# A change to a kernel

A Trainium2 kernel in raw Bass. Each change is traced through the code before it is run; then its result is given, and at the end why.

## The inputs

From the reference program:

~~~python
D_MODEL = 1024
BATCH = 1
SEQ = 1024
DEPTH = 1
CHUNK = 64
BLOCK_Q = 128
N_BRANCH = 4
HEAD_DIM = 64
BRANCH_HEADS = 4
BRANCH_WIDTH = BRANCH_HEADS * HEAD_DIM
LRU_WIDTH = BRANCH_WIDTH
LRU_BLOCKS = BRANCH_HEADS
LRU_BLOCK = LRU_WIDTH // LRU_BLOCKS
LRU_C = 8.0
CONV_W = 4
SB_HEADS = BRANCH_HEADS
SB_WIDTH = BRANCH_WIDTH
GDN_HEADS = BRANCH_HEADS
GDN_WIDTH = BRANCH_WIDTH
RW_HEADS = BRANCH_HEADS
RW_WIDTH = BRANCH_WIDTH
W_LORA = 32
A_LORA = 32
G_LORA = 64
RW_LN_EPS = 64e-5
FFN_DIM = 2816
FFN_CONV_W = 3
EPS = 1e-6
LRU_IN = (LRU_WIDTH, LRU_WIDTH)
SB_IN = (SB_WIDTH, SB_WIDTH, SB_WIDTH)
GDN_IN = (GDN_WIDTH, GDN_WIDTH, GDN_WIDTH, GDN_WIDTH, GDN_HEADS, GDN_HEADS)
RW_IN = (RW_WIDTH, RW_WIDTH, RW_WIDTH, W_LORA, A_LORA, G_LORA)
MIXER_IN = (sum(LRU_IN), sum(SB_IN), sum(GDN_IN), sum(RW_IN))
IN_DIM = sum(MIXER_IN)
kernel_name = "hybrid_gated_parallel_mixer_trunk"
~~~

The reference program's inputs, by name, type and shape:

~~~text
x: float32 [1, 1024, 1024]
c: float32 [1, 1024]
norm1_g: float32 [1, 1024]
norm2_g: float32 [1, 1024]
final_g: float32 [1024]
w_ada: float32 [1, 1024, 6144]
b_ada: float32 [1, 6144]
w_in: float32 [1, 1024, 3208]
lru_conv_w: float32 [1, 4, 256]
lru_conv_b: float32 [1, 256]
lru_w_r: float32 [1, 4, 64, 64]
lru_b_r: float32 [1, 256]
lru_w_i: float32 [1, 4, 64, 64]
lru_b_i: float32 [1, 256]
lru_lambda: float32 [1, 256]
gdn_conv_w: float32 [1, 4, 768]
gdn_a_log: float32 [1, 4]
gdn_dt_bias: float32 [1, 4]
gdn_norm_g: float32 [1, 64]
rw_mu: float32 [1, 896]
rw_w0: float32 [1, 256]
rw_w_up: float32 [1, 32, 256]
rw_a0: float32 [1, 256]
rw_a_up: float32 [1, 32, 256]
rw_g_up: float32 [1, 64, 256]
rw_k_k: float32 [1, 256]
rw_k_a: float32 [1, 256]
rw_r_k: float32 [1, 4, 64]
rw_ln_g: float32 [1, 256]
rw_ln_b: float32 [1, 256]
w_branch: float32 [1, 4, 256, 1024]
w_gate: float32 [1, 4, 1024, 1024]
b_gate: float32 [1, 4, 1024]
w_out: float32 [1, 1024, 1024]
ffn_w_gate: float32 [1, 1024, 2816]
ffn_w_up: float32 [1, 1024, 2816]
ffn_conv_w: float32 [1, 3, 2816]
ffn_w_down: float32 [1, 2816, 1024]
~~~

## The kernel

This version passes the check below. Parts that the changes do not touch are left out, as marked.

~~~python
from contextlib import ExitStack
import numpy as np
import concourse.bass as bass
from concourse import mybir
F32 = mybir.dt.float32
F32R = mybir.dt.float32r
ALU = mybir.AluOpType
ACT = mybir.ActivationFunctionType
P = 128
D = 1024
S = 1024
KT = D // P
HALF = 512
NB = S // P
EPS = 1e-6
RW_LN_EPS = 64e-5
HEAD = 64
CHUNK = 64
W_COLS = 10 * P
FFN = 2816
FT = FFN // P
GT = 4
NG = FT // GT
UG = 2 * GT + 4
U_MIX, U_BR, U_OUT, U_FFN = 26, 58, 62, 70
UNITS = U_FFN + 2 * FT + 4 * NG + 2
OUT_ORDER = [0, 1, 2, "gate", 3, 4, "up", 5, 6, 7]
OUT_POS = {m: U_OUT + p for p, m in enumerate(OUT_ORDER)}
FIRST_SLOT = {"gate": 2, "up": 3}
P_TILES, P_EARLY = 20, 16
RW_TILES, GDN_TILES, L_TILE = range(10, 16), range(16, 24), 24
P_ROW = {**{10 + n: n for n in range(6)}, **{16 + n: 10 + n for n in range(6)}, 22: 18, 23: 19}
LORA_ROW = [6, 7, 8, 9, 16, 17]
SB_STEPS = [(b, hd) for b in reversed(range(NB)) for hd in range(4)]
# ... lines 35 to 48 stand in the diff
                 + ["ws"] + _SUM + ["+rw_p2", "ws", "+gd_g1"] + _SUM + ["+gd_g2", "rw_m1", "gd_m", "rw_m2"]),
    "functions": (["rw_tokVA", "rw_tokBK", "rw_x", "gd_eg", "uw"]
                  + ["+rw_sq", "+rw_ex", "+rw_ex", "+rw_ex", "+rw_dec", "+gd_sq", "+gd_bb", "+rw_ln", "+rw_rn"]
                  + ["+gd_ln", "+gd_rn", "rw_y", "gd_y2", "+gd_dt", "gd_lno", "gd_rno", "rw_y2", "rw_lno", "rw_rno"]),
# ... lines 53 to 60 stand in the diff
for _group, _labels in EVENTS.items():
    ORDER[_group] = [(_l[1:], 0) for _l in _labels if _l[0] == "+"]
    for _i in range(NB):
        ORDER[_group] += [(_l[1:], _i + 1) if _l[0] == "+" else (_l, _i) for _l in _labels if _l[0] != "+" or _i < NB - 1]
PAR = {}
_n = 0
for _name, _w in (("n1", 8), ("n2", 8), ("nf", 8), ("b_ada", 48), ("lru_cw", 8), ("lru_cb", 2), ("lru_br", 2),
                  ("lru_bi", 2), ("lru_lam", 2), ("gdn_cw", 24), ("rw_mu", 7), ("rw_w0", 2), ("rw_a0", 2),
                  ("rw_kk", 2), ("rw_ka", 2), ("rw_rk", 2), ("rw_lng", 2), ("rw_lnb", 2), ("b_gate", 32),
                  ("ffn_cw", 66), ("gdn_ng", 1), ("alog", 4), ("dtb", 4)):
    PAR[_name] = slice(_n, _n + _w)
    _n += _w
NPAR = _n
MASKS = ["ident", "tri", "suffix", "bd", "past", "npast", "reset", "ones"]
M = {n: i for i, n in enumerate(MASKS)}
CHUNK_MASKS = ["tri", "strict", "nstrict", "neg", "lv1", "lv1T", "lv2", "lv4", "lv8", "lv16", "lv32", "ident"]
CM = {n: len(MASKS) * P + i * CHUNK for i, n in enumerate(CHUNK_MASKS)}
MSK_TILES = len(MASKS) + len(CHUNK_MASKS) * CHUNK // P
def mask_table():
    r = np.arange(P)[:, None]
    c = np.arange(P)[None, :]
    same = (r // CHUNK) == (c // CHUNK)
    t = {"ident": r == c, "tri": same & (c >= r), "strict": same & (c > r), "suffix": same & (r > c),
         "bd": (r // HEAD) == (c // HEAD), "ones": (r >= 0) & (c >= 0),
         "past": c < r, "npast": c >= r, "reset": (r >= 0) & (c % CHUNK != 0)}
    for s in (1, 2, 4, 8, 16, 32):
        t[f"lv{s}"] = (r // (2 * s) == c // (2 * s)) & (r % (2 * s) >= s) & (c % (2 * s) < s)
    t["lv1T"] = t["lv1"].T
    out = {k: v.astype(np.float32) for k, v in t.items()}
    out["nstrict"] = -out["strict"]
    out["neg"] = np.where(t["tri"], 0.0, -1e30).astype(np.float32)
    own = lambda m: np.where(r < CHUNK, m[:, :CHUNK], m[:, CHUNK:])
    return np.concatenate([out[n] for n in MASKS] + [own(out[n]) for n in CHUNK_MASKS], axis=1)
def program(nc, a, out):
    ctx = ExitStack()
    with ctx:
        def sb(name, shape, dt=F32):
            return ctx.enter_context(nc.sbuf_tensor(name, shape, dt))
        sems = {}
        group_of = {label.lstrip("+"): group for group, labels in EVENTS.items() for label in labels}
        emitted = {group: 0 for group in EVENTS}
        def sem(name):
            name = group_of.get(name, name)
            if name not in sems:
                sems[name] = ctx.enter_context(nc.semaphore(name))
            return sems[name]
        def done(label, i):
            group = group_of[label]
            assert (label, i) == ORDER[group][emitted[group]], (label, i, ORDER[group][emitted[group]])
            emitted[group] += 1
            return sem(label)
        def at(label, i, nth=None):
            places = [n for n, e in enumerate(ORDER[group_of[label]]) if e == (label, i)]
            return places[-1 if nth is None else nth - 1] + 1
# ... lines 115 to 128 left out
        state = sb("state", [P, 2, 2, P])
# ... lines 130 to 146 left out
        mbank = ctx.enter_context(nc.psum_tensor("mbank", [P, 4, HALF], F32))
        gb = [gbank[:, i, :] for i in range(4)]
        mb = [mbank[:, i, :] for i in range(4)]
# ... lines 150 to 177 left out
        rw = {}
        rw["r"], rw["k"], rw["v"], rw["sw"], rw["sa"] = (pblk[:, n * 256:(n + 1) * 256] for n in range(5))
        rw["gate"] = gz[:, 0:256]
        for n_ in ("gs", "gm", "ex0", "exn", "kkr", "t1", "rn"):
            rw[n_] = xroom(256)
        for n_, c_ in (("ex1", 256), ("ar", 1024), ("bm", 256), ("km", 256), ("bt", 256), ("kt", 256), ("tokVA", 512),
                       ("tokBK", 512), ("ltr", 256), ("akt", 256), ("rbt", 256), ("rkt", 256), ("T", 256), ("TT", 256),
                       ("Y", 256), ("x", 256), ("bon", 256), ("yc", 256), ("y2", 256)):
            rw[n_] = room("rw_" + n_, c_)
        rw["y"], rw["o"] = rw["x"], rw["yc"]
        xo[0] = 0
        gd = {}
        gd["acc"], gd["z"] = pblk[:, 1280:2048], gz[:, 256:512]
        for n_, c_ in (("sq", 512), ("rn", 512), ("kn", 256), ("kbq", 512), ("qd", 256), ("eg", 256), ("vb", 256), ("kbe", 256),
                       ("kd", 256), ("ltr", 256), ("qkt", 256), ("T", 256), ("TT", 256), ("Y", 256), ("dt", 256),
                       ("bb", 512), ("o", 256), ("y2", 256), ("rno", 256)):
            gd[n_] = room("gd_" + n_, c_)
        rw["bonp"] = rw["gs"]
        ars = [rw["ar"][:, 0:512], rw["ar"][:, 512:1024]]
        uw, u_all = room("uw", 512), room("u", 512)
        rw["u"], gd["u"] = u_all[:, 0:256], u_all[:, 256:512]
# ... lines 199 to 221 left out
        def _(sp):
# ... lines 223 to 252 left out
            for t in range(2):
                cols = slice(t * P, (t + 1) * P)
# ... lines 255 to 278 left out
            def block_out(i):
                sp.wait_ge(sem("gated"), i * 4 + 4)
# ... lines 281 to 300 left out
            sp.wait_ge(sem("gated"), 4 * NB)
# ... lines 302 to 332 left out
        def _(pool):
# ... lines 334 to 337 left out
            pool.memset(state[:], 0.0).then_inc(sem("zero_set"), 1)
            pool.wait_ge(sem("zero_set"), 5)
            def split(u, slot, landed, cols=KT * P, used=None, to=None):
# ... lines 341 to 348 left out
                pieces = [slice(n * w, (n + 1) * w) for n in range(4)]
# ... lines 350 to 407 left out
        def _(pe):
# ... lines 409 to 415 left out
            def gemm(bank, slot, hf, rhs_hi, rhs_lo, ks, first=0, last=None, off=0):
                last = 3 * ks if last is None else last
                for q in range(first, last):
                    k, which = divmod(q, 3)
                    w = (w_lo if which == 2 else w_hi)[:, slot, off + k * P:off + (k + 1) * P]
# ... lines 421 to 450 left out
            def in_job(j, first=0, last=None):
                u, hf = 10 + j // 2, j % 2
                if first == 0:
                    pe.wait_ge(sem("w_split"), u + 1)
                    pe.wait_ge(sem(f"gb{2 * hf}_read"), u)
                mm = gemm(2 * hf, u % 2, hf, h_hi, h_lo, KT, first, last)
# ... lines 457 to 514 left out
            def gates(i, upto):
                while at_mm[i] < upto:
                    if at_mm[i] < 120:
                        n, q = divmod(at_mm[i], 60)
                    else:
                        n, q = 2 + (at_mm[i] - 120) // 48, (at_mm[i] - 120) % 48
                    if q == 0:
                        pe.wait_ge(sem("w_split"), i * 4 + (U_MIX + 1 + n))
                    hf, q = divmod(q, 30 if n < 2 else 24)
                    job = 2 * n + hf
                    if q < 24:
                        if q == 0:
                            pe.wait_ge(sem(f"gb{2 * hf}_read"), i * 4 + (U_MIX + n))
                        step = min(upto - at_mm[i], 24 - q)
                        mm = gemm(2 * hf, n % 2, hf, h_hi, h_lo, KT, q, q + step)
                        if q + step == 24:
                            mm.then_inc(sem(f"gb{2 * hf}_full"), 1)
                    else:
                        if q == 24 and i * 4 + job == 0:
                            for nm, c_ in (("lru_hi", 2), ("lru_lo", 2), ("sb_hi", 8), ("sb_lo", 8)):
                                pe.wait_ge(sem(nm), c_)
                        elif q == 24:
                            pe.wait_ge(sem("gated"), i * 4 + job)
                        step = min(upto - at_mm[i], 30 - q)
                        mm = gemm(1, n, hf, ra[:, 4 * n:4 * n + 2], ra[:, 4 * n + 2:4 * n + 4], 2, q - 24,
                                  q - 24 + step, KT * P)
                        if q + step == 30:
                            mm.then_inc(sem("gb1_full"), 1)
                    at_mm[i] += step
            for n in range(len(SB_STEPS) + 1):
# ... lines 545 to 551 left out
                if 0 <= t < 4:
                    gates(0, FILL_TAIL[t])
# ... lines 554 to 570 left out
            gates(0, FILL_PRE[0])
# ... lines 572 to 574 left out
            gates(0, FILL_PRE[1])
# ... lines 576 to 582 left out
            def gd_sums(i):
                pe.wait_ge(sem("gd_bb"), at("gd_bb", i))
                pe.wait_ge(sem("gd_ln"), at("gd_ln", i))
                for h in range(4):
                    for c in (slice(0, 64), slice(64, 128)):
# ... lines 588 to 592 left out
            gates(0, FILL_PRE[2])
            gd_sums(0)
            for i in range(NB):
                ar_i = ars[i % 2]
                chunks = (slice(0, 64), slice(64, 128))
                def heads(bank, lhs, rhs, signal=None, off=0, first=None):
                    for h in range(4):
                        hc = slice(h * 64, h * 64 + 64)
                        for c in chunks:
                            mm = pe.matmul(mb[bank][c, off + h * 64:off + h * 64 + 64], lhs[c, hc],
                                           m_("ident")[c, c] if rhs is None else rhs[c, hc],
                                           start=True if first is None else first and h == 0, stop=True,
                                           skip_group_check=first is not None)
                    if signal:
                        mm.then_inc(done(signal, i), 1)
                def scores(b0, key, both, signal):
                    for h in range(4):
                        r, t = 64 * (h % 2), h // 2
                        for c in chunks:
                            out_ = mb[b0 + h % 2][c, 0:256].rearrange("p (w t n) -> p w t n", w=2, t=2)[:, :, t, :]
                            rhs = both[r:r + 64, t * 256:(t + 1) * 256].rearrange("p (w n) -> p w n", w=2)[:, :, c]
                            last = pe.matmul(out_, key[r:r + 64, t * P + c.start:t * P + c.stop], rhs, start=True, stop=True)
# ... lines 615 to 620 left out
                pe.wait_ge(sem("rw_ar"), at("rw_ar", i, 2))
                for t in range(2):
                    pe.transpose(mb[3][:, t * P:(t + 1) * P], rw["v"][:, t * P:(t + 1) * P], m_("ident"))
                for t in range(2):
                    last = pe.transpose(mb[3][:, (2 + t) * P:(3 + t) * P], ar_i[:, t * 256:t * 256 + P], m_("ident"))
# ... lines 626 to 630 left out
                pe.wait_ge(sem("rw_km"), at("rw_km", i))
                scores(0, rw["km"], ar_i, "rw_p6")
                pe.wait_ge(sem("rw_tl"), at("rw_tl", i))
# ... lines 634 to 636 left out
                gates(i, FILL_S1[0])
                pe.wait_ge(sem("rw_bm"), at("rw_bm", i))
                pe.wait_ge(sem("rw_tokBK"), at("rw_tokBK", i))
                scores(2, rw["bm"], ar_i, None)
                for h in range(4):
                    r, t = 64 * (h % 2), h // 2
                    for c, other in zip(chunks, chunks[::-1]):
                        last = pe.matmul(mb[2 + h % 2][other, 256 + t * 64:320 + t * 64], rw["bm"][r:r + 64, t * P + c.start:t * P + c.stop],
                                         ar_i[r:r + 64, t * 256 + c.start:t * 256 + c.stop], start=True, stop=True)
                last.then_inc(done("rw_p7", i), 1)
                pe.wait_ge(sem("rw_akt"), at("rw_akt", i, 2))
                for h in range(4):
                    r, t = 64 * (h % 2), h // 2
                    for c, other in zip(chunks, chunks[::-1]):
                        last = pe.matmul(mb[h % 2][other, t * 64:t * 64 + 64], ar_i[r:r + 64, t * 256 + c.start:t * 256 + c.stop],
                                         rw["bm"][r:r + 64, t * P + c.start:t * P + c.stop], start=True, stop=True)
                last.then_inc(done("rw_p8", i), 1)
                pe.wait_ge(sem("gd_dtm"), at("gd_dtm", i))
                pe.wait_ge(sem("rw_bonp"), at("rw_bonp", i))
                pe.matmul(gb[3][:, 0:256], m_("bd"), rw["bonp"], start=True, stop=True).then_inc(done("rw_p3", i), 1)
                gates(i, FILL_S1[1])
                pe.wait_ge(sem("rw_ltr"), at("rw_ltr", i, 3))
                heads(3, rw["akt"], rw["tokVA"], "rw_r1")
                pe.wait_ge(sem("rw_bon"), at("rw_bon", i))
                for t in range(4):
                    last = pe.matmul(gb[3][:, t * P:(t + 1) * P], gd["bb"][:, t * P:(t + 1) * P],
                                     m_("tri" if t < 2 else "ident"), start=True, stop=True)
                last.then_inc(done("gd_g3", i), 1)
                pe.wait_ge(sem("gd_kn"), at("gd_kn", i))
                pe.wait_ge(sem("rw_T"), at("rw_T", i, 1))
                for t in range(2):
                    pe.transpose(mb[1][:, t * P:(t + 1) * P], gd["kn"][:, t * P:(t + 1) * P], m_("ident"))
                for t in range(2):
                    last = pe.transpose(mb[1][:, (2 + t) * P:(3 + t) * P], gd["acc"][:, (4 + t) * P:(5 + t) * P], m_("ident"))
                last.then_inc(done("gd_g4", i), 1)
                gates(i, FILL_S1[2])
                pe.wait_ge(sem("rw_x"), at("rw_x", i))
                pe.wait_ge(sem("gd_kb"), at("gd_kb", i))
                scores(2, gd["kn"], gd["kbq"], "gd_g5")
# ... lines 676 to 681 stand in the diff
                    o_, r_ = bank[dst, hc], rhs[src, hc]
                    if s_:
                        o_, r_ = halves(o_, s_, upper), halves(r_, s_, upper)
                    return pe.matmul(o_, lhs[src, hc], r_, start=True, stop=True)
                for lv in range(5):
                    size = 2 << lv
                    wide = None if lv == 0 else size
                    pe.wait_ge(sem("gd_T"), at("gd_T", i, lv + 1))
                    for h in range(4):
                        inv_product(mb[3], gd["ltr"], gd["T"], h, c0, c0, wide)
                        inv_product(mb[0], rw["ltr"], rw["T"], h, c1, c0, wide)
                        inv_product(mb[0], rw["ltr"], rw["T"], h, c0, c1, wide)
                        mm = inv_product(mb[3], gd["ltr"], gd["T"], h, c1, c1, wide)
                    mm.then_inc(done("inv_Y", i), 1)
                    gates(i, FILL_INV[lv])
                    pe.wait_ge(sem("gd_Ym"), at("gd_Ym", i, lv + 1))
                    if lv:
                        pe.wait_ge(sem("gd_TT"), at("gd_TT", i, lv))
                    if lv < 4:
                        for h in range(4):
                            inv_product(gb[3], gd["TT"], gd["Y"], h, c0, c0, size)
                            inv_product(mb[1], rw["TT"], rw["Y"], h, c1, c0, size)
                            inv_product(mb[1], rw["TT"], rw["Y"], h, c0, c1, size)
                            mm = inv_product(gb[3], gd["TT"], gd["Y"], h, c1, c1, size)
                        mm.then_inc(done("inv_Z", i), 1)
                    for h in range(4):
                        for n_, b_ in enumerate((rw, gd)):
                            bank = mb[2][:, 256 * n_:256 * n_ + 256]
                            inv_product(bank, b_["Y"], b_["TT"], h, c0, c0, size, 1)
                            mm = inv_product(bank, b_["Y"], b_["TT"], h, c1, c1, size, 1)
# ... lines 712 to 719 stand in the diff
                            last = pe.matmul(mb[bank][r:r + 64, o_:o_ + 64], key[c, h * 64:h * 64 + 64],
                                             b_["TT"][c, h * 64:h * 64 + 64], start=True, stop=True)
                last.then_inc(done("r3", i), 1)
                gates(i, FILL_STATE[0])
                def from_state(par_):
                    R = slice(64 * par_, 64 * par_ + 64)
                    if par_:
                        pe.wait_ge(sem("gd_S"), at("gd_S", i, 4))
                    elif i:
                        pe.wait_ge(sem("gd_S"), at("gd_S", i - 1))
                    else:
                        pe.wait_ge(sem("zero_set"), 5)
                    if par_ == 0:
# ... lines 733 to 772 stand in the diff
                to_state(0)
                if i < NB - 1:
                    key_norm(i + 1)
                gates(i, FILL_STATE[2])
                from_state(1)
                if i < NB - 1:
                    gd_norm(i + 1)
                gates(i, FILL_STATE[3])
                to_state(1)
                if i < NB - 1:
                    gd_sums(i + 1)
                gates(i, FILL_STATE[4])
                pe.wait_ge(sem("rw_y"), at("rw_y", i))
                pe.wait_ge(sem("gd_S"), at("gd_S", i, 8))
                pe.matmul(mb[0][:, 0:256], m_("bd"), rw["y"], start=True, stop=True).then_inc(done("rw_m1", i), 1)
                pe.wait_ge(sem("gd_y2"), at("gd_y2", i))
                pe.matmul(mb[1][:, 0:256], m_("bd"), gd["y2"], start=True, stop=True).then_inc(done("gd_m", i), 1)
                gates(i, FILL_STATE[5])
                pe.wait_ge(sem("rw_y2"), at("rw_y2", i))
                pe.matmul(mb[0][:, 256:512], m_("bd"), rw["y2"], start=True, stop=True).then_inc(done("rw_m2", i), 1)
                gates(i, FILL_STATE[6])
            pe.wait_ge(sem("gated"), 4 * NB)
            for hf in range(2):
                pe.wait_ge(sem(f"gb{2 * hf}_read"), U_BR)
            with pe.Fori(0, 2) as i:
                for n in range(2):
                    pe.wait_ge(sem("w_split"), i * 2 + (U_BR + 1 + n))
                    for q in range(4):
                        br, bank = q % 2, 2 * (q % 2)
                        pe.wait_ge(sem("gated"), i * 8 + (4 * NB - 1 + 4 * n + q))
                        pe.wait_ge(sem("o_lo"), 1 + br)
                        for hf in range(2):
                            mm = gemm(bank + hf, n, hf, ra[:, 4 * br:4 * br + 2], ra[:, 4 * br + 2:4 * br + 4], 2, off=q * 256)
                        mm.then_inc(sem("br_full"), 1)
            def out_unit(m, slot, first):
                pe.wait_ge(sem("w_split"), OUT_POS[m] + 1)
                for hf in range(2):
                    if first:
                        pe.wait_ge(sem("gated"), 6 * NB)
                    else:
                        pe.wait_ge(sem("x1"), m * 2 + hf - 3)
                    if first and slot == 0:
# ... lines 815 to 843 left out
            def first_tile():
                for hf in range(2):
                    pe.wait_ge(sem("x1"), 2 * KT - 1 + hf)
                    for k in range(KT):
# ... lines 848 to 850 left out
                        for up, s_ in enumerate(FIRST_SLOT.values()):
# ... lines 852 to 916 left out
        def _(act):
# ... lines 918 to 977 left out
            for c in range(2):
# ... lines 979 to 981 left out
                act.activation(fa[:, 13, :], mbank[:, 0:2, :].rearrange("p b s -> p (b s)"), ACT.Sigmoid,
                               bias=pc("lru_br", c)).then_inc(sem("lru_gates"), 1)
                act.activation(fa[:, 14, :], mbank[:, 2:4, :].rearrange("p b s -> p (b s)"), ACT.Sigmoid,
# ... lines 985 to 1000 left out
            def sb_sigmoids(n):
                b, hd = SB_STEPS[n]
                keys = (b + 1) * P
                z = mbank[:, 0:2, :].rearrange("p b s -> p (b s)")[:, 0:keys]
# ... lines 1005 to 1012 left out
            def sb_copy(n):
# ... lines 1014 to 1018 left out
                act.activation(fa[:, 14 + n % 2, 0:keys], mbank[:, 2:4, :].rearrange("p b s -> p (b s)")[:, 0:keys],
# ... lines 1020 to 1096 left out
            def prep_norms(i):
                act.activation(gd["sq"], gd["acc"][:, 0:512], ACT.Square).then_inc(done("gd_sq", i), 1)
                c = slice(4 * i, 4 * i + 4)
# ... lines 1100 to 1119 left out
            for i in range(NB):
                ahead = i < NB - 1
                def gate_sig(job):
                    n, hf = divmod(job, 2)
                    act.wait_ge(sem(f"gb{2 * hf}_full"), i * 4 + (U_MIX + 1 + n))
                    if i * 4 + job:
                        act.wait_ge(sem("gated"), i * 4 + job)
# ... lines 1127 to 1136 left out
                act.activation(rw["tokVA"], mb[3], ACT.Copy).then_inc(done("rw_tokVA", i), 1)
                act.wait_ge(sem("rw_p5"), at("rw_p5", i))
                act.activation(rw["tokBK"], mb[2], ACT.Copy).then_inc(done("rw_tokBK", i), 1)
# ... lines 1140 to 1148 left out
                act.activation(uw.rearrange("p (c n) -> p c n", c=2), mbank[:, 0::3, 0:256], ACT.Copy).then_inc(done("uw", i), 1)
# ... lines 1150 to 1156 left out
                act.wait_ge(sem("rw_Yd"), at("rw_Yd", i, 2))
                act.activation(rw["y"], mb[2][:, 0:256], ACT.Copy).then_inc(done("rw_y", i), 1)
                act.wait_ge(sem("gd_Yd"), at("gd_Yd", i, 2))
# ... lines 1160 to 1193 left out
            def last_square(hf):
                c = slice(hf * HALF, (hf + 1) * HALF)
# ... lines 1196 to 1209 left out
            for n in range(2 * KT):
                hf, k = divmod(n, KT)
                c = slice(hf * HALF, (hf + 1) * HALF)
# ... lines 1213 to 1263 left out
        def _(dve):
# ... lines 1265 to 1299 left out
            def softplus(nth, y, n, out_ap):
                st = sp_t[:, :, 0:n]
                done = sem("softplus_steps")
                dve.scalar_tensor_tensor(st[:, 1, :], y, -1.0, y, ALU.mult, ALU.max).then_inc(sem("softplus_abs"), 1)
                dve.wait_ge(sem("softplus_exp"), nth)
                dve.tensor_scalar(st[:, 3, :], st[:, 2, :], 1.0, None, ALU.add).then_inc(sem("softplus_1p"), 1)
                dve.wait_ge(sem("softplus_1p"), nth)
                dve.tensor_scalar(st[:, 5, :], st[:, 3, :], 1.0, None, ALU.subtract).then_inc(done, 1)
                dve.wait_ge(done, 8 * nth - 7)
                dve.tensor_scalar(st[:, 6, :], st[:, 5, :], 0.0, None, ALU.is_equal).then_inc(done, 1)
                dve.tensor_scalar(st[:, 7, :], st[:, 5, :], 1e-8, None, ALU.max).then_inc(done, 1)
                dve.wait_ge(done, 8 * nth - 5)
                dve.reciprocal(st[:, 5, :], st[:, 7, :]).then_inc(done, 1)
                dve.wait_ge(sem("softplus_ln"), nth)
                dve.wait_ge(done, 8 * nth - 4)
                dve.tensor_tensor(st[:, 5, :], st[:, 5, :], st[:, 4, :], ALU.mult).then_inc(done, 1)
                dve.wait_ge(done, 8 * nth - 3)
                dve.tensor_tensor(st[:, 5, :], st[:, 5, :], st[:, 6, :], ALU.add).then_inc(done, 1)
                dve.wait_ge(done, 8 * nth - 2)
                dve.tensor_tensor(st[:, 5, :], st[:, 5, :], st[:, 2, :], ALU.mult).then_inc(done, 1)
                dve.wait_ge(done, 8 * nth - 1)
                dve.scalar_tensor_tensor(out_ap, y, 0.0, st[:, 5, :], ALU.max, ALU.add).then_inc(done, 1)
# ... lines 1322 to 1360 left out
            for c in range(2):
                x_, u_ = fa[:, c, :], fa[:, 12, :]
# ... lines 1363 to 1365 left out
                dve.tensor_scalar(u_, x_, pc("lru_cw", c * 4 + 3), pc("lru_cb", c), ALU.mult, ALU.add).then_inc(chain, 1)
                n += 1
                for t in range(1, 4):
                    dve.wait_ge(chain, n)
                    ins = dve.scalar_tensor_tensor(u_[:, t:], x_[:, 0:S - t], pc("lru_cw", c * 4 + 3 - t), u_[:, t:],
# ... lines 1371 to 1378 left out
                dve.tensor_tensor(fa[:, 14, :], fa[:, 14, :], u_, ALU.mult).then_inc(chain, 1)
# ... lines 1380 to 1390 left out
                dve.tensor_tensor_scan(u_, fa[:, 15, :], fa[:, 14, :], 0.0, ALU.mult, ALU.add).then_inc(sem("lru_scan"), 1)
                dve.wait_ge(sem("lru_scan"), c + 1)
                dve.wait_ge(sem("lru_gelu"), c + 1)
                dve.tensor_tensor(u_, u_, fa[:, 2 + c, :], ALU.mult).then_inc(sem("lru_o"), 1)
                dve.wait_ge(sem("lru_hi"), c + 1)
                dve.tensor_tensor(ra[:, 2 + c, :], u_, ra[:, c, :].bitcast(F32), ALU.subtract).then_inc(sem("lru_lo"), 1)
# ... lines 1397 to 1451 left out
            st = {"n": 0, "seen": 0}
            def did(ins):
                ins.then_inc(ch, 1)
                st["n"] += 1
                return st["n"]
            def after(k):
                if k > st["seen"]:
                    dve.wait_ge(ch, k)
                    st["seen"] = k
# ... lines 1461 to 1464 left out
            both = lambda b0: mbank[:, b0:b0 + 2, 0:256].rearrange("p b (w t c) -> p b w t c", w=2, t=2)
# ... lines 1466 to 1469 left out
            def prep_keys(i):
                dve.wait_ge(sem("pblk_in"), i * 16 + 16)
                dve.tensor_tensor(t2(rw["kkr"]), t2(k_), over_t(PAR["rw_kk"].start, 2), ALU.mult).then_inc(done("rw_kkr", i), 1)
                for t in range(2):
                    c = slice(t * P, (t + 1) * P)
# ... lines 1475 to 1481 left out
            def prep_bonus(i):
# ... lines 1483 to 1486 left out
                dve.tensor_tensor(t2(rw["bonp"]), t2(rw["bonp"]), over_t(PAR["rw_rk"].start, 2), ALU.mult).then_inc(done("rw_bonp", i), 1)
            def prep_decayed(i):
# ... lines 1489 to 1491 left out
                dve.tensor_tensor(ar[:, :, 1, :], t2(r_), t2(rw["ex1"]), ALU.mult).then_inc(done("rw_ar", i), 1)
                after(kk)
                dve.scalar_tensor_tensor(ar[:, :, 0, :], t2(rw["kkr"]), -1.0, t2(rw["ex0"]), ALU.mult, ALU.mult).then_inc(done("rw_ar", i), 1)
                dve.tensor_tensor(rw["km"], rw["t1"], rw["exn"], ALU.mult).then_inc(done("rw_km", i), 1)
            def prep_tails(i):
# ... lines 1497 to 1499 left out
                dve.tensor_tensor(rw["bm"], rw["bm"], rw["exn"], ALU.mult).then_inc(done("rw_bm", i), 1)
                dve.wait_ge(sem("rw_km"), at("rw_km", i))
                dve.tensor_tensor(c4(rw["kt"]), c4(rw["km"]), ends, ALU.mult).then_inc(done("rw_tl", i), 1)
                dve.wait_ge(sem("rw_bm"), at("rw_bm", i))
                dve.tensor_tensor(c4(rw["bt"]), c4(rw["bm"]), ends, ALU.mult).then_inc(done("rw_tl", i), 1)
# ... lines 1505 to 1519 left out
            for i in range(NB):
                ahead = i < NB - 1
                def gated(job):
                    n, hf = divmod(job, 2)
                    dve.wait_ge(sem(f"gb{2 * hf}_read"), i * 4 + (U_MIX + 1 + n))
                    dve.wait_ge(sem("gb1_full"), i * 4 + job + 1)
                    m_half = mix[:, hf * HALF:(hf + 1) * HALF]
                    if n == 0:
                        if hf == 0 and i:
                            dve.wait_ge(sem("block_stored"), 48 * i)
                        dve.tensor_tensor(m_half, sig, gb[1], ALU.mult).then_inc(sem("gated"), 1)
                    else:
                        k = did(dve.tensor_tensor(sig, sig, gb[1], ALU.mult))
                        after(k)
                        dve.tensor_tensor(m_half, m_half, sig, ALU.add).then_inc(sem("gated"), 1)
                def first_blocks(nm, b_, turned, signal, add):
                    T, TT = b_["T"], b_["TT"]
                    if nm == "gd":
                        did(dve.tensor_tensor(t64(TT), t64(b_["ltr"]), over4("lv1T"), ALU.mult))
                    dve.wait_ge(sem(signal), at(signal, i))
                    if nm == "rw":
                        k1 = did(dve.tensor_tensor(eo(T), turned, eo_mask("lv1"), ALU.mult))
                    else:
                        k1 = did(dve.tensor_tensor(t64(T), turned, over4("lv1"), ALU.mult))
                    after(k1)
                    k2 = did(dve.tensor_tensor(t64(TT), over4("ident"), t64(TT), ALU.add if nm == "rw" else ALU.subtract))
                    after(k2)
                    dve.tensor_tensor(t64(T), over4("ident"), t64(T), add).then_inc(done(f"{nm}_T", i), 1)
                dve.wait_ge(sem("rw_p6"), at("rw_p6", i))
                dve.tensor_tensor(eo(rw["akt"]), both(0)[:, :, 0], eo_mask("strict"), ALU.mult).then_inc(done("rw_akt", i), 1)
                dve.tensor_tensor(eo(rw["rkt"]), both(0)[:, :, 1], eo_mask("tri"), ALU.mult).then_inc(done("rw_akt", i), 1)
                dve.wait_ge(sem("rw_p7"), at("rw_p7", i))
                dve.tensor_tensor(eo(rw["ltr"]), mbank[:, 2:4, 256:384].rearrange("p b (t c) -> p b t c", t=2), eo_mask("nstrict"),
                                  ALU.mult).then_inc(done("rw_ltr", i), 1)
                dve.tensor_tensor(eo(rw["TT"]), both(2)[:, :, 0], eo_mask("lv1T"), ALU.mult).then_inc(done("rw_ltr", i), 1)
                dve.tensor_tensor(eo(rw["rbt"]), both(2)[:, :, 1], eo_mask("tri"), ALU.mult).then_inc(done("rw_ltr", i), 1)
                dve.wait_ge(sem("rw_p3"), at("rw_p3", i))
                dve.tensor_tensor(rw["bon"], gb[3][:, 0:256], v_, ALU.mult).then_inc(done("rw_bon", i), 1)
                dve.wait_ge(sem("rw_ltr"), at("rw_ltr", i, 2))
                first_blocks("rw", rw, mbank[:, 0:2, 0:P].rearrange("p b (t c) -> p b t c", t=2), "rw_p8", ALU.add)
                dve.wait_ge(sem("gd_g3"), at("gd_g3", i))
                dve.wait_ge(sem("gd_eg"), at("gd_eg", i))
                dve.tensor_tensor(kbq[:, :, 0, :], t2(gd["kn"]), t2(gb[3][:, 256:512]), ALU.mult).then_inc(done("gd_kb", i), 1)
                did(dve.tensor_tensor(t2(gd["qd"]), kbq[:, :, 1, :], t2(gd["eg"]), ALU.mult))
                dve.wait_ge(sem("gd_g4"), at("gd_g4", i))
                dve.tensor_tensor(h64(gd["vb"]), h64(mb[1][:, 256:512]), per_head(i, 1, 64), ALU.mult).then_inc(done("gd_tok", i), 1)
                dve.tensor_tensor(h64(gd["kbe"]), h64(mb[1][:, 0:256]), per_head(i, 4, 64), ALU.mult).then_inc(done("gd_tok", i), 1)
                dve.tensor_tensor(h64(gd["kd"]), h64(mb[1][:, 0:256]), per_head(i, 3, 64), ALU.mult).then_inc(sem("pblk_read"), 1)
                dve.wait_ge(sem("gd_g5"), at("gd_g5", i))
                dve.wait_ge(sem("gd_dt"), at("gd_dt", i))
                k = did(dve.tensor_tensor(eo(gd["ltr"]), both(2)[:, :, 0], eo(gd["dt"]), ALU.mult))
# ... lines 1571 to 1579 stand in the diff
                    for nm, b_, bank in (("rw", rw, 0), ("gd", gd, 3)):
                        dve.tensor_tensor(t64(b_["Y"]), t64(mb[bank][:, 0:256]), over4(f"lv{size}"), ALU.mult).then_inc(done(f"{nm}_Ym", i), 1)
                    if lv == 1 or lv == 3:
                        gated((lv + 1) // 2)
                    if lv == 2 and ahead:
                        prep_keys(i + 1)
                    if lv == 4 and ahead:
                        prep_key_scale(i + 1)
                    if lv < 4:
                        dve.wait_ge(sem("inv_Z"), at("inv_Z", i, lv + 1))
                        for nm, b_, bank in (("rw", rw, mb[1]), ("gd", gd, gb[3])):
                            T = halves(b_["T"], size, 0)
                            dve.tensor_tensor(T, T, halves(bank[:, 0:256], size, 0), ALU.subtract).then_inc(done(f"{nm}_T", i), 1)
                    dve.wait_ge(sem("inv_ZT"), at("inv_ZT", i, lv + 1))
                    for nm, b_, off in (("rw", rw, 0), ("gd", gd, 256)):
                        TT = halves(b_["TT"], size, 1)
                        dve.tensor_tensor(TT, TT, halves(mb[2][:, off:off + 256], size, 1), ALU.subtract).then_inc(done(f"{nm}_TT", i), 1)
# ... lines 1597 to 1604 stand in the diff
                        for t in range(2):
                            for r in (0, 64):
                                e_ = t * P + 64 * par_ + 63
                                decay = rw_dec[r:r + 64, i % 2, 2 * t + par_:2 * t + par_ + 1] if nm == "rw" else gd["eg"][r:r + 64, e_:e_ + 1]
                                dve.scalar_tensor_tensor(state[r:r + 64, st_, t, r:r + 64], state[r:r + 64, st_, t, r:r + 64],
                                                         decay, s_bank[r:r + 64, t * P + r:t * P + r + 64], ALU.mult,
                                                         ALU.add).then_inc(done(f"{nm}_S", i), 1)
                gated(3)
                new_values(0)
                if ahead:
                    prep_bonus(i + 1)
                dve.wait_ge(sem("rw_dec"), at("rw_dec", i))
                next_state(0)
                if ahead:
                    prep_decayed(i + 1)
                new_values(1)
                if ahead:
                    prep_tails(i + 1)
                next_state(1)
                if ahead:
                    prep_gd(i + 1)
                dve.wait_ge(sem("rw_m1"), at("rw_m1", i))
                dve.scalar_tensor_tensor(rw["yc"], mb[0][:, 0:256], -1.0 / HEAD, rw["y"], ALU.mult, ALU.add).then_inc(done("rw_yc", i), 1)
                dve.wait_ge(sem("gd_rno"), at("gd_rno", i))
                k = did(dve.scalar_tensor_tensor(gd["o"], mb[3][:, 0:256], pc("gdn_ng"), gd["rno"], ALU.mult, ALU.mult))
                after(k)
                dve.wait_ge(sem("gz_in"), i * 16 + 16)
                dve.tensor_tensor(gd["o"], gd["o"], gd["z"], ALU.mult).then_inc(done("gd_o", i), 1)
                dve.wait_ge(sem("rw_rno"), at("rw_rno", i))
                k = did(dve.tensor_tensor(rw["yc"], rw["yc"], rw["u"], ALU.mult))
                after(k)
                for t in range(2):
                    c = slice(t * P, (t + 1) * P)
                    k = did(dve.tensor_scalar(rw["yc"][:, c], rw["yc"][:, c], pc("rw_lng", t), pc("rw_lnb", t), ALU.mult, ALU.add))
                after(k)
                k = did(dve.tensor_tensor(rw["yc"], rw["yc"], rw["bon"], ALU.add))
                after(k)
                dve.tensor_tensor(rw["o"], rw["yc"], rw["gate"], ALU.mult).then_inc(done("rw_o", i), 1)
            for n in range(2):
                dve.wait_ge(sem(f"o_in{n}"), 16)
# ... lines 1645 to 1650 left out
            for m in range(KT):
                for n in range(2):
# ... lines 1653 to 1655 left out
                    dve.tensor_tensor(fa[:, 12 + s_, :], fa[:, 12 + s_, :],
                                      gbank[:, 2 * n:2 * n + 2, :].rearrange("p b s -> p (b s)"), ALU.mult).then_inc(sem("gated"), 1)
                    dve.wait_ge(sem(f"mix_in{m // 4}"), 16)
                    dve.wait_ge(sem("gated"), 4 * NB + t + 1)
# ... lines 1660 to 1670 left out
            def x1_half(m, hf):
                dve.wait_ge(sem("half_done"), 2 * m + hf + 1)
                c = slice(hf * HALF, (hf + 1) * HALF)
# ... lines 1674 to 1683 left out
            def add_last_squares(hf):
                c = slice(hf * HALF, (hf + 1) * HALF)
# ... lines 1686 to 1688 left out
            def h2_norm(n):
                hf, k = divmod(n, KT)
                c = slice(hf * HALF, (hf + 1) * HALF)
# ... lines 1692 to 1695 left out
            def h2_lo(n):
                hf, k = divmod(n, KT)
                c = slice(hf * HALF, (hf + 1) * HALF)
# ... lines 1699 to 1714 left out
            def ffn_dve(t, s_, up_half, cw):
# ... lines 1716 to 1722 left out
                for hf in range(2):
                    c = slice(hf * HALF, (hf + 1) * HALF)
# ... lines 1725 to 1729 left out
            def down_add(m, bank, count):
                dve.wait_ge(sem("half_done"), count)
                dve.scalar_tensor_tensor(fa[:, m, :], mbank[:, bank:bank + 2, :].rearrange("p b s -> p (b s)"),
# ... lines 1733 to 1750 left out
            def fin_add(m, hf):
                c = slice(hf * HALF, (hf + 1) * HALF)
# ... lines 1753 to 1755 left out
            def fin_norm(k, hf):
                c = slice(hf * HALF, (hf + 1) * HALF)
# ... lines 1758 to 1783 left out
    lru, sbw, gdn, rw = w[:, :512], w[:, 512:1280], w[:, 1280:2312], w[:, 2312:]
# ... lines 1785 to 1832 left out
~~~

## The check

Each version is built for the chip and then run in the instruction-level simulator with its race detector on. The run must end, and the outputs must be finite and agree with the reference within bounds. A version can fail by a data race, a semaphore race, a deadlock, NaN or inf, wrong values, a read of memory that it has not written, or a refusal by the build. The simulator fills memory that was never written with NaN and refuses most reads of bytes that still belong to an earlier tile.

## Change 1, to the kernel above

~~~diff
--- before.py
+++ after.py
@@ -35,14 +35,14 @@
 JOBS_AHEAD = 8
 LRU_JOBS = [range(0, 2), range(2, 5), range(5, JOBS_AHEAD)]
 FILL_TAIL, FILL_PRE = (6, 12, 18, 24), (30, 44, 50)
-FILL_S1 = (10, 22, 38, 50)
+FILL_S1 = (10, 22, 38, 43, 50)
 FILL_INV = (64, 78, 92, 106, 116)
 FILL_LAST = 122
 FILL_STATE = (130, 140, 152, 168, 184, 200, 216)
 E_HALF = float(np.exp(-0.5))
 _INV_P = ["inv_Y", "inv_Z", "inv_ZT"]
 _INV_T = ["rw_Ym", "gd_Ym", "rw_T", "gd_T", "rw_TT", "gd_TT"]
-_SUM = ["rw_s", "rw_Yd", "gd_s", "gd_Yd"]
+_SUM = ["rw_s", "gd_s", "rw_Yd", "gd_Yd"]
 EVENTS = {
     "products": (["rw_p4", "rw_p6", "rw_p5", "rw_p7", "rw_p8", "rw_p3", "rw_r1", "gd_g3", "gd_g4", "gd_g5", "gd_g6"]
                  + _INV_P * 4 + ["inv_Y", "inv_ZT", "r3"]
@@ -53,8 +53,8 @@
     "values": (["rw_akt", "rw_akt", "rw_ltr", "rw_ltr", "rw_ltr", "rw_bon", "rw_T", "gd_kb", "gd_tok", "gd_tok", "gd_ltr", "gd_qkt", "gd_T"]
                + _INV_T * 2 + _INV_T[:2] + ["+rw_kkr", "+rw_gs", "+rw_gs"] + _INV_T[2:] + _INV_T
                + ["rw_Ym", "gd_Ym", "+rw_gm", "+rw_k2", "rw_TT", "gd_TT"]
-               + ["rw_u", "gd_u", "+rw_bonp"] + ["rw_S"] * 4 + ["gd_S"] * 4
-               + ["+rw_ar", "+rw_ar", "+rw_km", "rw_u", "gd_u", "+rw_bm", "+rw_tl", "+rw_tl"] + ["rw_S"] * 4 + ["gd_S"] * 4
+               + ["new_u", "+rw_bonp"] + ["rw_S"] * 4 + ["gd_S"] * 4
+               + ["+rw_ar", "+rw_ar", "+rw_km", "new_u", "+rw_bm", "+rw_tl", "+rw_tl"] + ["rw_S"] * 4 + ["gd_S"] * 4
                + ["+gd_kn", "+gd_kq", "+gd_dtm", "rw_yc", "gd_o", "rw_o"]),
 }
 ORDER = {}
@@ -676,6 +676,7 @@
                 gates(i, FILL_S1[3])
                 pe.wait_ge(sem("gd_ltr"), at("gd_ltr", i))
                 heads(1, gd["ltr"], None, "gd_g6")
+                gates(i, FILL_S1[4])
                 c0, c1 = chunks
                 def inv_product(bank, lhs, rhs, h, src, dst, s_=None, upper=0):
                     hc = slice(h * 64, h * 64 + 64)
@@ -712,8 +713,12 @@
                     mm.then_inc(done("inv_ZT", i), 1)
                 gates(i, FILL_LAST)
                 for nm, off, b_, rhs, key in (("rw", 0, rw, rw["x"], rw["tokVA"][:, 256:512]), ("gd", 256, gd, gd["vb"], gd["kbe"])):
-                    pe.wait_ge(sem(f"{nm}_TT"), at(f"{nm}_TT", i, 5))
-                    heads(1, b_["TT"], rhs, off=off, first=nm == "rw")
+                    pe.wait_ge(sem("gd_TT"), at("gd_TT", i, 5))
+                    for h in range(4):
+                        u_ = 256 + off // 2 + h // 2 * 64
+                        for c in chunks:
+                            pe.matmul(mb[1 + h % 2][c, u_:u_ + 64], b_["TT"][c, h * 64:h * 64 + 64], rhs[c, h * 64:h * 64 + 64],
+                                      start=nm == "rw" and h < 2, stop=True, skip_group_check=True)
                     for h in range(4):
                         r, o_ = 64 * (h % 2), off // 2 + h // 2 * 64
                         for c, bank in zip(chunks, (0, 3)):
@@ -733,40 +738,41 @@
                         pe.wait_ge(sem("uw"), at("uw", i))
                     for st in range(2):
                         for t in range(2):
-                            w_ = par_ * 256 + st * P + t * 64
-                            last = pe.matmul(mb[1][R, st * 256 + t * P:st * 256 + (t + 1) * P], uw[:, w_:w_ + 64],
-                                             state[:, st, t, :], start=False, stop=True, skip_group_check=True)
+                            w_, u_ = par_ * 256 + st * P + t * 64, 256 + st * P + t * 64
+                            for e, r in enumerate((0, 64)):
+                                last = pe.matmul(mb[1 + e][R, u_:u_ + 64], uw[r:r + 64, w_:w_ + 64], state[r:r + 64, st, t, r:r + 64],
+                                                 start=False, stop=True, skip_group_check=True)
                     last.then_inc(done("ws", i), 1)
                 def to_state(par_):
                     R = slice(64 * par_, 64 * par_ + 64)
-                    for nm, b_, st, yb, s_bank in (("rw", rw, 0, 2, mb[0]), ("gd", gd, 1, 3, gb[1])):
+                    def from_queries(nm, st, yb):
                         for t in range(2):
-                            q_ = (ar_i[:, t * 256 + P + 64 * par_:t * 256 + P + 64 * par_ + 64] if nm == "rw"
-                                  else gd["qd"][:, t * P + 64 * par_:t * P + 64 * par_ + 64])
-                            pe.matmul(mb[yb][:, t * P + 64 * par_:t * P + 64 * par_ + 64], state[:, st, t, :], q_,
-                                      start=(par_ == 0 and t == 0), stop=True, skip_group_check=True)
-                        pe.wait_ge(sem(f"{nm}_u"), at(f"{nm}_u", i, par_ + 1))
+                            y_ = slice(t * P + 64 * par_, t * P + 64 * par_ + 64)
+                            for r in (0, 64):
+                                q_ = ar_i[r:r + 64, t * 256 + P + 64 * par_:t * 256 + P + 64 * par_ + 64] if nm == "rw" else gd["qd"][r:r + 64, y_]
+                                pe.matmul(mb[yb][r:r + 64, y_], state[r:r + 64, st, t, r:r + 64], q_,
+                                          start=nm == "gd" and par_ == 0 and t == 0, stop=True, skip_group_check=True)
+                    from_queries("gd", 1, 3)
+                    pe.wait_ge(sem("new_u"), at("new_u", i, par_ + 1))
+                    from_queries("rw", 0, 2)
+                    for nm, terms, s_bank in (("rw", ((rw["tokBK"][R, 0:256], rw["u"]), (rw["tokBK"][R, 256:512], rw["tokVA"])), mb[0]),
+                                              ("gd", ((gd["kd"][R, :], gd["u"]),), gb[1])):
                         if nm == "gd" and par_ == 0:
                             pe.wait_ge(sem("gated"), i * 4 + 4)
                         for t in range(2):
-                            c = slice(t * P, (t + 1) * P)
-                            if nm == "rw":
-                                pe.matmul(s_bank[:, c], rw["tokBK"][R, c], rw["u"][R, c],
-                                          start=True, stop=False)
-                                last = pe.matmul(s_bank[:, c], rw["tokBK"][R, 256 + t * P:256 + (t + 1) * P], rw["tokVA"][R, c],
-                                                 start=False, stop=True)
-                            else:
-                                last = pe.matmul(s_bank[:, c], gd["kd"][R, c], gd["u"][R, c], start=True, stop=True)
+                            for n_, (key, val) in enumerate(terms):
+                                for r in (0, 64):
+                                    hc = slice(t * P + r, t * P + r + 64)
+                                    last = pe.matmul(s_bank[r:r + 64, hc], key[:, hc], val[R, hc], start=n_ == 0,
+                                                     stop=n_ == len(terms) - 1)
                         last.then_inc(done(f"{nm}_s", i), 1)
-                        terms = [(b_["u"], rw["rbt"] if nm == "rw" else gd["qkt"])]
-                        if nm == "rw":
-                            terms.append((rw["tokVA"], rw["rkt"]))
-                        for h in range(4):
-                            r, c = 64 * (h % 2), (h // 2) * P + 64 * par_
+                    for nm, terms, yb in (("rw", ((rw["u"], rw["rbt"]), (rw["tokVA"], rw["rkt"])), 2), ("gd", ((gd["u"], gd["qkt"]),), 3)):
+                        for t in range(2):
                             for lhs, rhs in terms:
-                                last = pe.matmul(mb[yb][r:r + 64, c:c + 64], lhs[R, h * 64:h * 64 + 64],
-                                                 rhs[R, h * 64:h * 64 + 64], start=False, stop=True,
-                                                 skip_group_check=True)
+                                for r in (0, 64):
+                                    hc, c = slice(t * P + r, t * P + r + 64), t * P + 64 * par_
+                                    last = pe.matmul(mb[yb][r:r + 64, c:c + 64], lhs[R, hc], rhs[R, hc], start=False, stop=True,
+                                                     skip_group_check=True)
                         last.then_inc(done(f"{nm}_Yd", i), 1)
                 from_state(0)
                 gates(i, FILL_STATE[1])
@@ -1571,9 +1577,9 @@
                 after(k)
                 dve.tensor_tensor(t64(gd["ltr"]), t64(gd["ltr"]), over4("strict"), ALU.mult).then_inc(done("gd_ltr", i), 1)
                 dve.tensor_tensor(eo(gd["qkt"]), both(2)[:, :, 1], eo(gd["dt"]), ALU.mult).then_inc(done("gd_qkt", i), 1)
-                gated(0)
                 dve.wait_ge(sem("gd_qkt"), at("gd_qkt", i))
                 first_blocks("gd", gd, t64(mb[1][:, 0:256]), "gd_g6", ALU.subtract)
+                gated(0)
                 for lv in range(5):
                     size = 2 << lv
                     dve.wait_ge(sem("inv_Y"), at("inv_Y", i, lv + 1))
@@ -1597,8 +1603,8 @@
                 def new_values(par_):
                     R = slice(64 * par_, 64 * par_ + 64)
                     dve.wait_ge(sem("ws"), at("ws", i, par_ + 1))
-                    for nm, off in (("rw", 0), ("gd", 256)):
-                        dve.tensor_copy(u_all[R, off:off + 256], mb[1][R, off:off + 256]).then_inc(done(f"{nm}_u", i), 1)
+                    dve.tensor_copy(u_all[R, :].rearrange("p (q e c) -> p e q c", e=2, c=64),
+                                    mbank[R, 1:3, 256:512].rearrange("p e (q c) -> p e q c", c=64)).then_inc(done("new_u", i), 1)
                 def next_state(par_):
                     for nm, st_, s_bank in (("rw", 0, mb[0]), ("gd", 1, gb[1])):
                         dve.wait_ge(sem(f"{nm}_s"), at(f"{nm}_s", i, par_ + 1))
~~~

### Trace

1. Hunks in order.
   - `FILL_S1` becomes (10, 22, 38, 43, 50). `_SUM` becomes rw_s, gd_s, rw_Yd, gd_Yd.
   - In "values", each `rw_u, gd_u` pair becomes one `new_u`.
   - PE: `gates(i, FILL_S1[4])` follows the gd_g6 product.
   - PE: the u products go to `mb[1 + h % 2]`, columns 256:512, instead of all of mb[1]; both passes wait on `gd_TT`.
   - PE `from_state`/`to_state`: K=128 products become 64-row pieces; the gd queries come first, the rw queries after `new_u`; the Yd sums follow both state sums.
   - DVE: `gated(0)` moves behind `first_blocks("gd")`.
   - DVE `new_values`: one copy from `mbank[R, 1:3, 256:512]` into `u_all`.

2. Event order. Per `to_state`, PE now emits rw_s, gd_s, rw_Yd, gd_Yd, the order of `_SUM`. DVE emits new_u, then (block i+1) rw_bonp, four rw_S, four gd_S; then rw_ar twice, rw_km, new_u, rw_bm, rw_tl twice, S×8. `next_state` still loops rw then gd with 2×2 increments. The assertion in `done` holds; `at("new_u", i, 1)` and `(…, 2)` find two places. No printed line still names rw_u or gd_u as a label.

3. Can the gate fills deadlock with the moved `gated(0)`? Job 0 is matmuls 0–29, so 38 already completes `gb1_full` for it. Job 1 has q = 24 at matmul 54, where PE waits `gated` ≥ 4i+1. Fills 43 and 50 stop short of 54. DVE reaches `gated(0)` after `first_blocks("gd")`, which waits only for gd_g6; PE emits that after `gd_ltr` and fill 43. PE then passes 50, waits gd_T, emits inv_Y, and only at fill 64 needs `gated`. By then DVE has gone through first_blocks. Its wait on gb0_read comes from the ACT sigmoid for job 0. If ACT sits in a job 1 sigmoid waiting `gated`, what could PE need from ACT before gd_g6? After `rw_x` and gd_dt, already passed, only the DVE-produced `gd_ltr`; no cycle in the printed lines. `FILL_S1[4]` exists in the lengthened tuple.

4. Does the moved read of gb[1] meet a PE write? `gated(0)` reads gb[1]; PE next writes gb[1] at matmul 54 behind that `gated` wait. Ordered.

5. u products. Was waiting for rw_TT lost? `gd_TT` at 5 is a later DVE increment of the same "values" semaphore than rw_TT at 5, so it covers both, and covers the DVE reads of mb[2], which held ZT in columns 0:512. mb[1]'s Z read was four levels' work earlier (rw_T), also covered.

6. Written bits in banks 1 and 2. For rw, h=0 starts mb[1] column 256 and h=1 starts mb[2] column 256; each starts for both chunks, so all four quadrants clear. rw h=2,3 write column 320 with start=False: bits clear, overwrite. gd writes 384 and 448, again clear, overwrite. The Trainium skill's PSUM page states this clearing over the 2 KiB bank and written quadrants. `from_state` then adds at `256 + st*128 + t*64` in bank 1+e, the same columns for h = 2t+e: bits set, accumulate.

7. Does rw Y still begin cleanly, now that `start` is true only for gd? mb[2] columns 0:256 had their bits cleared by h=1's starts in step 6, and r3 goes only to mb[0] and mb[3]. The par_=0 queries at columns 0:64 and 128:192 overwrite; par_=1 at 64:128 and 192:256 also find clear bits. The Yd products then add on set bits. In mb[3], gd starts at t=0 for r=0 and r=64, clearing all quadrants before t=1. No later start hits mb[2] or mb[3] among the printed lines until Y is read; the hidden norm and sum helpers cannot be checked here.

8. Algebra of the split. State is zeroed and updated only at `[r:r+64, st, t, r:r+64]`, so the off-diagonal blocks are zero. `uw[r:r+64, ...]` times the diagonal block equals the old K=128 product. For the queries, output rows r come only from rows r of state. For the sums, `next_state` reads only `s_bank[r:r+64, t*P+r:...]`, exactly the blocks written. The rw sums start on term 0 and add on term 1 per t; starting t=1 clears bits only after t=0 is finished. Values agree.

9. The copy. Source dims are p, e=2 (bank step 512), q=4, c=64; destination is `(q e c)`, so element q*128+e*64+c. q = 2st+t gives head 2t+e at 256·st + 64h. All four heads land in order. It is one PSUM input and an fp32 SBUF output on VectorE, a four-dim pattern; legal.

10. Bank conflicts around that copy. After `ws`, DVE reads mb[1] and mb[2] on R. PE meanwhile runs gates (gb) and the gd queries (mb[3]), then waits `new_u` before the rw queries touch mb[2]. For par_=1 the same wait applies at nth 2. mb[3] was read by ACT's uw; `from_state(0)` waits for uw. Closed by `pe.wait_ge(sem("new_u"), ...)`.

11. Row tiles sharing a bank and quadrant. The Trainium skill warns that TensorE writes from different row tiles into one bank × quadrant collide. In `from_state`, row tile 0 writes only mb[1] and row tile 64 only mb[2]. In the queries, row tile r writes partitions r. In the sums everything uses row tile R. Query r=64 to mb[2][64:128] and then the Yd write from row tile 0 to the same place are separated by eight rw and four gd sum matmuls into other banks, and the TensorE page has matmuls completing in program order. For gd, the rw queries and sums also intervene. r3 sends chunk 0 to mb[0] and chunk 1 to mb[3]. No adjacent clash.

12. State and u hazards. DVE rewrites rw state after rw_s and gd state after gd_s; both queries precede those on PE. mb[0] and gb[1] sums of par_=1 follow `gd_S` nth 4, so the earlier read is over. `gated(3)` precedes `new_values(0)`, and PE checks `gated` ≥ 4i+4 before gb[1]. `new_values(1)` writes u rows 64:128 while Yd of par_=0 reads rows 0:64. The next block's rewrite of rows 0:64 waits a later `ws`, after those reads. gd["qd"], read before `new_u`, was finished behind DVE's `after(k)` and then gd_TT. ACT's rw_y reads mb[2] after rw_Yd nth 2, while PE writes mb[3].

13. Weighing. Nothing printed fails. The riskiest new access is DVE's read of mb[2] beside the rw Y columns, closed by the `new_u` wait placed ahead of `from_queries("rw", 0, 2)`; next comes rw Y without a start, closed by the h=1 starts. What remains open is hidden code that might depend on the dropped labels or bank layout. The forecast is a pass.

Verdict before the run: it passes the check (chance of passing: 87 in 100).

### Result

The version failed with a data race.

~~~text
PsumBankConflict: PSUM bank conflict (core 0): PE WRITE(mbank) and the earlier PE WRITE(mbank) both use PSUM bank 6, partitions 64-95, and nothing orders them: the earlier instruction is PE instruction #2141 and engine PE is only synchronized with PE instructions through #2123. PSUM collision: two Tensor Engine matmuls from different row tiles (stationary operands at SBUF partitions 64 and 0, tiling mode 64x64) write the same PSUM bank quadrant (partitions 64-127 and 64-127) without ordering. The PE array runs different row tiles of one tiling mode concurrently; on trn2 this is NRT error 1004 (PSUM_COLLISION) at 4 or more fp32 columns per matmul and silently wrong sums at 1-2 columns.
Prior Instruction I-3278 :  PE Matmult out=[dt.float32@mbank_set+132224:[[2048, 64], [1, 64]]] in=[dt.float32@fa_set+1317760:[[20480, 64], [1, 64]], dt.float32@state_set+32960:[[512, 64], [1, 64]]] start_tensor_calc=False stop_tensor_calc=True tile_size=(64, 64) tile_position=(64, 64) 
Current Instruction I-3293 :  PE Matmult out=[dt.float32@mbank_set+132096:[[2048, 64], [1, 64]]] in=[dt.float32@fa_set+10304:[[20480, 64], [1, 64]], dt.float32@fa_set+19008:[[20480, 64], [1, 64]]] start_tensor_calc=False stop_tensor_calc=True tile_size=(64, 64) tile_position=(0, 64) 
~~~

## Trying a fix

Bank 6 is `mb[2]`. The prior instruction is the rw query with par_=0, t=1, r=64: `state` rows 64-127, element 132224 = 64*2048 + 1024 + 128. The current one is the first rw Yd product with r=64: `rw["u"]` rows 0-63, column 0. The new 64-row queries use row tile r, while Yd uses row tile `R`. Intervening sums and queue order do not synchronise them, so step 11's argument fails. A PE wait on `rw_s` before Yd covers both query sets, in both passes. The same slip recurs: par_=0 Yd writes partitions 64-127 of `mb[2]` and `mb[3]` from tile 0, then `from_state(1)` and the gd queries write there from tile 64. `gd_S` follows `gd_s`, now ahead of Yd; a `gd_Yd` wait in `from_state(1)` covers both.

~~~diff
--- before.py
+++ after.py
@@ -730,4 +730,5 @@
                     R = slice(64 * par_, 64 * par_ + 64)
                     if par_:
+                        pe.wait_ge(sem("gd_Yd"), at("gd_Yd", i, 1))
                         pe.wait_ge(sem("gd_S"), at("gd_S", i, 4))
                     elif i:
@@ -767,4 +768,5 @@
                                                      stop=n_ == len(terms) - 1)
                         last.then_inc(done(f"{nm}_s", i), 1)
+                    pe.wait_ge(sem("rw_s"), at("rw_s", i, par_ + 1))
                     for nm, terms, yb in (("rw", ((rw["u"], rw["rbt"]), (rw["tokVA"], rw["rkt"])), 2), ("gd", ((gd["u"], gd["qkt"]),), 3)):
                         for t in range(2):
~~~

Each wait counts completed PE products already emitted, so neither can deadlock, and no count in `ORDER` changes. `rw_s` follows every query of its pass; `gd_Yd` follows every Yd product of pass 0. The later `new_u` wait orders the second rw queries behind `ws`. The remaining risk is a bank conflict in a left-out helper, such as `gd_norm` beside the new read of `mb[2]`, which the first fault could have hidden. A pass is likely. Chance of passing: 85 in 100.

The patched version passed the check.

The pass confirms that the two waits leave no row-tile clash the check can see; it did not test either wait alone, and the patched version was not run on a chip. The patch cures the fault and keeps the change whole. It gives up queueing `Yd` before the rw sums complete. For `from_state(1)` a wait on `rw_Yd` would do; the gd product needs to be awaited only before the second gd queries.

## Why change 1 failed

The deciding rule is on the Trainium skill's PSUM page: different row tiles may not access one PSUM bank at the same time, and software must synchronise them. Before the change the queries and `from_state` contracted over all 128 rows, so they were no row tiles of the 64-row mode, and `from_state` wrote only `mb[1]`.

On a chip it is unclear: thirteen matmuls intervene, and the skill's TensorE page reports program-order completion, which the message does not accept.

The trace in hindsight. Step 11 went wrong. It named the very pair, "Query r=64 to mb[2][64:128] and then the Yd write from row tile 0", and closed it by the sum matmuls between them and by program order. The count of sums is right; the conclusion treats distance on the queue as synchronisation, against the PSUM page's warning that the step itself cites.

"For gd, the rw queries and sums also intervene" fails likewise: the gd queries come after `ws`, so `new_u` does not cover them against the gd `Yd` in `mb[3]`. The step also cleared `from_state` without comparing its second pass with the first pass's `Yd`, although step 1 had noted that `Yd` now follows both state sums. The patched version orders all of these. Step 5 has a slip that changes nothing: the last Z read of `mb[1]` is at `lv` 3, one level before the u products and not four, and `gd_TT` at 5 still covers it. Step 13's "Nothing printed fails" falls with step 11. It named `new_u` as the closing line for the copy, which holds, but not for these writes.

To carry over. When a full-height matmul is split into 64-row pieces, list for each PSUM bank and quadrant the row tiles that write it, and require between two different ones of one tiling mode an explicit PE drain or a PE wait on an increment that is ordered after the earlier write, whether PE or an engine that waited for PE gives it. Intervening matmuls do not satisfy the check.
